# A change to a kernel

A Trainium2 kernel in Tile. Each change is traced through the code before it is run; then its result is given, and at the end why.

## The inputs

From the reference program:

~~~python
D_MODEL = 1024
BATCH = 1
SEQ = 256
DEPTH = 2
CTX_LEN = 256
GRID_W = 64
S5_WIDTH = 512
S5_GROUP = 16
S5_GROUPS = S5_WIDTH // S5_GROUP
S5_STATE = 64
DT_MIN = 1e-3
DT_MAX = 1e-1
MLA_HEADS = 8
MLA_NOPE = 64
MLA_ROPE = 32
MLA_V = 64
MLA_Q_RANK = 384
MLA_KV_RANK = 256
MLA_SCALE = (MLA_NOPE + MLA_ROPE) ** -0.5
WIN_Q_HEADS = 8
WIN_KV_HEADS = 2
WIN_GROUP = WIN_Q_HEADS // WIN_KV_HEADS
WIN_HEAD_DIM = 64
WINDOW = 128
BLOCK = 128
WIN_SCALE = WIN_HEAD_DIM ** -0.5
N_BRANCH = 3
BRANCH_WIDTH = 512
N_EXPERTS = 16
EXPERT_FF = 1024
CAPACITY_FACTOR = 2
ROPE_BASE = 10000.0
LN_EPS = 1e-6
NEG_INF = -1e30
ALPHA = (2 * DEPTH) ** 0.25
BETA = (8 * DEPTH) ** -0.25
IN_SIZES = (S5_WIDTH, MLA_Q_RANK, MLA_KV_RANK, MLA_ROPE,
            WIN_Q_HEADS * WIN_HEAD_DIM, WIN_KV_HEADS * WIN_HEAD_DIM, WIN_KV_HEADS * WIN_HEAD_DIM,
            N_BRANCH * D_MODEL)
D_IN = sum(IN_SIZES)
IN_POINTS = tuple(int(p) for p in np.cumsum(IN_SIZES)[:-1])
~~~

The reference program's inputs, by name, type and shape:

~~~text
x: float32 [1, 256, 1024]
c: float32 [1, 1024]
ctx: float32 [1, 256, 1024]
c_ctx: float32 [1024]
w_ada: float32 [2, 1024, 6144]
b_ada: float32 [2, 6144]
w_in: float32 [2, 1024, 5024]
s5_lam_re: float32 [2, 2, 32, 64]
s5_lam_im: float32 [2, 2, 32, 64]
s5_log_dt: float32 [2, 2, 32]
s5_b_re: float32 [2, 2, 32, 64, 16]
s5_b_im: float32 [2, 2, 32, 64, 16]
s5_c_re: float32 [2, 2, 32, 16, 64]
s5_c_im: float32 [2, 2, 32, 16, 64]
s5_d: float32 [2, 512]
s5_w_glu: float32 [2, 512, 512]
s5_b_glu: float32 [2, 512]
mla_q_norm: float32 [2, 384]
mla_w_uq: float32 [2, 384, 768]
mla_kv_norm: float32 [2, 256]
mla_w_ukv: float32 [2, 256, 1024]
win_sink: float32 [2, 8]
w_branch: float32 [2, 3, 512, 1024]
w_out: float32 [2, 1024, 1024]
ln1_g: float32 [2, 1024]
ln1_b: float32 [2, 1024]
ln2_g: float32 [2, 1024]
ln2_b: float32 [2, 1024]
w_router: float32 [2, 1024, 16]
w_gate: float32 [2, 16, 1024, 1024]
w_up: float32 [2, 16, 1024, 1024]
w_down: float32 [2, 16, 1024, 1024]
~~~

## The kernel

This version passes the check below. Parts that the changes do not touch are left out, as marked.

~~~python
import math
import numpy as np
import concourse.bass as bass
from concourse import mybir
F32 = mybir.dt.float32
F32R = mybir.dt.float32r
AF = mybir.ActivationFunctionType
OP = mybir.AluOpType
AX = mybir.AxisListType
PSUM = bass.MemoryType.PSUM
D = 1024
KT = 8
# ... lines 13 to 84 left out
class Arena:
# ... lines 86 to 90 left out
    def alloc(self, name, want, low=False):
# ... lines 92 to 94 left out
        while i < self.n:
            if self.stamp[i] is None:
# ... lines 97 to 99 left out
            while j < self.n and self.stamp[j] is not None:
                j += 1
            for at in range(i, j - need + 1):
                edge = (at == i) + (at + need == j)
                key = (0, -at) if low == "top" else (0, at) if low else (max(self.stamp[at:at + need]), -edge, -at)
                if best is None or key < best[0]:
                    best = (key, at)
            i = j
        if best is None:
# ... lines 109 to 127 left out
    def free(self, *names):
        self.t += 1
        for name in names:
            at, need = self.live.pop(name)
            self.stamp[at:at + need] = [self.t] * need
            self.used -= need
class Net:
# ... lines 135 to 139 left out
    def buf(self, name, cols, low=False, at=None):
        return self.A.alloc(name, cols, low) if at is None else self.A.alloc_at(name, at, cols)
    def free(self, *names):
        self.A.free(*names)
    def rot(self, name, cols, n, low=False, at=None):
        bufs = [self.buf(f"{name}#{i}", cols, low, None if at is None else at + cols * i) for i in range(n)]
        at = [0]
        def nxt():
            at[0] += 1
            return bufs[(at[0] - 1) % n]
        return nxt
    def unrot(self, **names):
        for name, n in names.items():
            self.free(*[f"{name}#{i}" for i in range(n)])
    def ps(self, tag, shape=(128, 512)):
        bufs = {"mm": 2, "F": 1, "ad": 1, "tp": 2, "sc": 2}[tag]
        self.uid += 1
        return self.psum.tile(list(shape), F32, tag=tag, bufs=bufs, name=f"{tag}{self.uid}")
    def acc4(self):
        return [self.ps(tag) for tag in ("mm", "mm", "F", "ad")]
    def fill(self, *gens):
        self.fillq += gens
    def tick(self, us):
        self.debt += us
        while self.debt > 0 and self.fillq:
# ... lines 165 to 167 left out
    def step(self):
        try:
            us = next(self.fillq[0])
            self.debt -= us
            self.ada_debt += us * self.ADA[self.l]
        except StopIteration:
            self.fillq.pop(0)
        while self.adaq and self.ada_debt > 0:
            try:
                self.ada_debt -= next(self.adaq[0])
            except StopIteration:
                self.adaq.pop(0)
    def drain(self, ada=False):
        while self.fillq:
            self.step()
        while ada and self.adaq:
            for _ in self.adaq.pop(0):
                pass
# ... lines 186 to 188 left out
    def copy(self, out, in_, eng=None):
        if eng is None:
# ... lines 191 to 205 left out
    def dump(self, name, ap):
        if self.dbg is not None and (name in self.dbg or "*" in self.dbg):
# ... lines 208 to 261 left out
        for h in range(2):
            v.scalar_tensor_tensor(y[:, hs[h]], P[h], nm, gb[:, 0, hs[h]], op0=OP.add, op1=OP.mult)
        if not again:
            v.scalar_tensor_tensor(x, y, r, gb[:, 1], op0=OP.mult, op1=OP.add)
            return
        v.scalar_tensor_tensor(x, y, r, gb[:, 1], op0=OP.mult, op1=OP.add, accum_out=nm)
        v.tensor_scalar(nm, nm, -1.0 / D, None, op0=OP.mult)
        nc.scalar.activation(y, x, AF.Square, bias=nm, accum_out=sq)
        v.tensor_scalar(sq, sq, 1.0 / D, EPS, op0=OP.mult, op1=OP.add)
        self.pow_(r2, sq, self.mhalf)
        return nm, r2
    def ln_final(self, out, x, nm, r2):
        nc = self.nc
        nb = self.small.tile([128, 1], F32, name="nbias", bufs=4)
        nc.vector.tensor_tensor(nb, nm, r2, op=OP.mult)
        nc.vector.tensor_scalar(out[:, 0:512], x[:, 0:512], nm, r2, op0=OP.add, op1=OP.mult)
        nc.scalar.activation(out[:, 512:], x[:, 512:], AF.Identity, bias=nb, scale=r2)
    def ada_start(self):
        nc = self.nc
        ct = self.small.tile([128, KT * 2], F32, name="ct", bufs=1)
        self.load(ct, self.ins["c2"])
        th = self.small.tile([128, KT * 2], F32, name="cth", bufs=1)
        nc.scalar.activation(th, ct, AF.Tanh, scale=0.5)
        nc.vector.memset(self.sc, 0.0)
        nc.vector.scalar_tensor_tensor(th, th, 1.0, ct, op0=OP.add, op1=OP.mult)
        nc.vector.tensor_scalar(self.sc.rearrange("p (k s) -> p k s", s=32)[:, :, 0:2],
                                th.rearrange("p (k s) -> p k s", s=2), 0.5, None, op0=OP.mult)
    def ada_first(self, l, own, tiles):
        nc = self.nc
        v = nc.vector
        bt, two = own[:, 512:528].rearrange("p (m k) -> p m k", m=2), own[:, 528:530]
        v.tensor_scalar(bt[:, 1], bt[:, 1], 1.0, None, op0=OP.add)
        v.tensor_reduce(two, self.c("idn").rearrange("p (j s) -> p s j", j=4)[:, 0:2], axis=AX.X, op=OP.add)
        scv = self.sc.rearrange("p (k s) -> p k s", s=32)
        for b in range(KT):
            pt = self.ps("sc")
            for r in range(2):
                for j in range(4):
                    k = 4 * r + j
                    self.mm(pt[32 * j:32 * j + 32, 0:256], scv[:, k, :], tiles[b][:, 256 * k:256 * k + 256], r == 0, r == 1)
            R = own[:, 256 * (b % 2):256 * (b % 2) + 256]
            self.copy(R, pt[:, 0:256], "v")
            for m in range(2):
                self.mm(pt[:, 256 + 2 * m:258 + 2 * m], R[:, 128 * m:128 * m + 128], two, True, True)
            v.tensor_tensor(self.modT[l % 2][:, 0:2, b], pt[:, 256:260].rearrange("p (m s) -> p m s", m=2),
# ... lines 307 to 317 stand in the diff
            ws = []
            for h in range(2):
                ws.append(self.astg())
                self.load(ws[h], src[k, :, 1024 * h:1024 * h + 1024])
            for h in range(2):
                for j in range(4):
                    i = self.mm(pt[32 * j:32 * j + 32, 256 * h:256 * h + 256], scv[:, k, :],
                                ws[h][:, 256 * j:256 * j + 256], k == 0 and h == 0, k == KT - 1)
                    if inorder or k == 0 and h + j:
                        self.tc.keep_in_program_order(i)
            yield 1.6
        nc.vector.tensor_tensor(R, pt, R, op=OP.add)
        tp = self.ps("tp")
        for b in range(4):
            self.tr(tp[:, b * 128:(b + 1) * 128], R[:, b * 128:(b + 1) * 128])
        tv = tp.rearrange("p (b jj jm s) -> p jj jm b s", b=4, jj=2, jm=2)
        for jj in range(2):
            m = 2 * g + jj
            dst = self.modT[l % 2][:, m].rearrange("p (jm b) s -> p jm b s", jm=2)
            self.nc.vector.tensor_copy(dst, tv[:, jj, :, :, 0:2])
            if m in (1, 4):
                nc.vector.tensor_scalar(self.modT[l % 2][:, m], self.modT[l % 2][:, m], 1.0, None, op0=OP.add)
        yield 0.0
    def mod_row(self, l, m, s, dst, scale=1.0):
        mt = self.modT[l % 2][:, m, :, s]
        parts = self.small.tile([128, 2, KT], F32R, name="modparts", bufs=1)
        self.put(parts, mt)
        for h in range(2):
            pt = self.ps("sc")
            for k in range(4):
                for r in range(2):
                    row = parts[:, r, 4 * h + k:4 * h + k + 1].to_broadcast([128, 128])
                    self.mm(pt[:, 128 * k:128 * k + 128], row, self.idnr, r == 0, r == 1)
            self.nc.scalar.activation(dst[:, h * 512:(h + 1) * 512], pt, AF.Copy, scale=scale)
    def split(self, hi, lo, src, pool=True):
        nc = self.nc
        nc.scalar.activation(hi, src, AF.Copy)
        self.n_sp = getattr(self, "n_sp", 0) + 1
        eng = nc.gpsimd if pool and self.n_sp % 3 == 0 else nc.vector
        eng.tensor_tensor(lo, src, hi.bitcast(F32), op=OP.subtract)
    def put(self, dst, src):
        self.nc.scalar.activation(dst[:, 0], src, AF.Copy)
        self.nc.vector.tensor_tensor(dst[:, 1], src, dst[:, 0].bitcast(F32), op=OP.subtract)
    def mm3(self, out, a, b, start, stop):
        (ah, al), (bh, bl) = a, b
# ... lines 363 to 368 left out
    def branch_parts(self, l, b, oT, q0):
# ... lines 370 to 378 left out
        self.free(f"o{b}_{l}")
        return eh, el
    def wload(self, src, a, n):
        st = self.stg()[:, :a * n].rearrange("p (a n) -> p a n", a=a)
        self.load(st, src)
        return st
    def wsplit(self, st, a, n, scale=None):
        h = a // 2
        parts = []
        for i in range(2):
            w = self.R.tile([128, 2, 512], F32R, name="wc", bufs=self.NWC)
            hi, lo = [w[:, r, :h * n].rearrange("p (a n) -> p a n", a=h) for r in range(2)]
            src = st[:, h * i:h * i + h]
            if scale is not None:
                self.n_sc = getattr(self, "n_sc", 0) + 1
                eng = self.nc.vector if self.n_sc % 2 == 0 else self.nc.gpsimd
                eng.tensor_tensor(src, src, scale[:, h * i:h * i + h], op=OP.mult)
            self.split(hi, lo, src, scale is None)
            parts += [(hi[:, k], lo[:, k]) for k in range(h)]
        def get(k, c=slice(None)):
            return parts[k][0][:, c], parts[k][1][:, c]
        return get
    def wchunk(self, src, a, n):
        return self.wsplit(self.wload(src, a, n), a, n)
    def modulated_split(self, l, x, in_place, step, stats):
        nc = self.nc
        mt = self.modT[l % 2]
        xns = {}
        for t in range(4):
            xns[t] = x[t] if in_place[t] else self.buf(f"xn{t}", D)
            if t in stats:
                self.ln_final(xns[t], x[t], *stats[t])
            else:
                self.ln_apply(xns[t], x[t], "va"[t % 2])
        step(None, None)
        hh, hl = [self.block(f"h{r}", F32R).rearrange("p (k n) -> p k n", k=KT) for r in range(2)]
        part = lambda k, c: (hh[:, k, c], hl[:, k, c])
        tmps = self.rot("htmp", 512, 3)
        units = [(k, s) for k in range(KT) for s in range(2)] if l == 0 else [(k, s) for s in range(2) for k in range(KT)]
        for u in range(0, 16, 2):
            (k, s), (k1, s1) = units[u:u + 2]
            next(self.first, None)
            if s1 and k1 > 2 and k1 % 2:
                step(part, (k1 - 3) // 2)
            tp, h = self.ps("tp"), tmps()
            for i, (k, s) in enumerate(units[u:u + 2]):
                for t in range(2):
                    self.tr(tp[:, 256 * i + 128 * t:256 * i + 128 * t + 128], xns[2 * s + t][:, k * 128:(k + 1) * 128])
            for i, (k, s) in enumerate(units[u:u + 2]):
                c = slice(256 * i, 256 * i + 256)
                scale, shift = mt[:, 1, k, s:s + 1], mt[:, 0, k, s:s + 1]
                nc.scalar.activation(hh[:, k, 256 * s:256 * s + 256], tp[:, c], AF.Identity, bias=shift, scale=scale)
                nc.vector.tensor_scalar(h[:, c], tp[:, c], scale, shift, op0=OP.mult, op1=OP.add)
            if s != units[u][1]:
                hi, lo = hh[:, k], hl[:, k]
            else:
                c = slice(256 * s, 256 * s + 256)
                h = h.rearrange("p (k n) -> p k n", k=2)
# ... lines 437 to 443 stand in the diff
    def s5_setup(self, l, S, NP):
        nc = self.nc
        v, g = nc.vector, nc.gpsimd
        S["rho"] = rho = self.small.tile([128, 32], F32, name="s5rho", bufs=1)
        S["fr"] = self.small.tile([128, 32], F32, name="s5fr", bufs=1)
        big = max(23 * 32, 256 * (NP + 1), 1024)
        ws, wt, used = self.buf("s5ws", big), self.buf("s5wt", 320 * NP + 1152), [0]
        def part(n):
            used[0] += n
            return wt[:, used[0] - n:used[0]]
        prm = part(96).rearrange("p (a n) -> p a n", a=3)
        self.load(prm, self.ins["s5_prm"][l])
        dsk = part(16)[:, 0:4]
        self.load(dsk, self.ins["s5_dk"][l])
        cb = [part(64 * NP).rearrange("p (r d j h) -> p r d j h", r=2, d=2, j=NP),
              part(64 * NP).rearrange("p (r d j h) -> p r d j h", r=2, d=2, j=NP)]
        def load_part(j0):
            for t, n in zip(cb, ("s5_b", "s5_c")):
                for r_ in range(2):
                    self.load(t[:, r_], self.ins[n][l].rearrange("p (r d j h) -> p r d j h", r=2, d=2, j=16)
                              [:, r_, :, j0:j0 + NP])
        n = [0]
        W = ws[:, 0:23 * 32]
        def t32():
            n[0] += 1
            return W[:, 32 * (n[0] - 1):32 * n[0]]
        lr, li, ld = prm[:, 0], prm[:, 1], prm[:, 2]
        keep = [lambda i: i]
        tt = lambda o, a, b, op: keep[0](v.tensor_tensor(o, a, b, op=op))
        gt = lambda o, a, b, op: keep[0](g.tensor_tensor(o, a, b, op=op))
        dt, x, mag, th, kk, r = t32(), t32(), t32(), t32(), t32(), t32()
        g.tensor_tensor(dt, self.econst.to_broadcast([128, 32]), ld, op=OP.pow)
        tt(x, lr, dt, OP.mult)
        g.tensor_tensor(mag, self.econst.to_broadcast([128, 32]), x, op=OP.pow)
        tt(th, li, dt, OP.mult)
        v.tensor_scalar(kk, th, 1.0 / TWO_PI, MAGIC, op0=OP.mult, op1=OP.add)
        v.tensor_scalar(kk, kk, MAGIC, None, op0=OP.subtract)
        v.scalar_tensor_tensor(r, kk, -C1, th, op0=OP.mult, op1=OP.add)
        v.scalar_tensor_tensor(r, kk, -C2, r, op0=OP.mult, op1=OP.add)
        v.scalar_tensor_tensor(r, kk, -C3, r, op0=OP.mult, op1=OP.add)
        v.tensor_scalar(r, r, 3.1415925, -3.1415925, op0=OP.min, op1=OP.max)
        sn, sh = t32(), t32()
        nc.scalar.activation(sn, r, AF.Sin)
        nc.scalar.activation(sh, r, AF.Sin, scale=0.5)
        cm1, ai, cmag, am1, ar = t32(), t32(), t32(), t32(), t32()
# ... lines 489 to 527 left out
        yield
# ... lines 529 to 545 left out
        kp = self.ps("sc")
        kpv = kp.rearrange("p (q d c) -> p q d c", q=4, d=2)
        CEf = [t.rearrange("p d j e h -> p d j (e h)") for t in CE]
        for j0 in range(0, 16, NP):
# ... lines 550 to 565 left out
            for d in range(2):
# ... lines 567 to 589 left out
                yield
# ... lines 591 to 605 left out
            yield
            BZ = ws[:, 0:128 * NP].rearrange("p (r d j c) -> p r d j c", r=2, d=2, j=NP)
            g.memset(BZ, 0.0)
            for g2 in range(2):
                rows = slice(64 * g2, 64 * g2 + 64)
                for r_ in range(2):
                    self.copy(BZ[rows, r_, :, :, 16 * g2:16 * g2 + 16], BB[rows, r_], "v" if r_ else "a")
# ... lines 613 to 620 left out
            yield
# ... lines 622 to 632 left out
        mps = [self.ps("sc") for _ in range(2)]
        for x_ in range(2):
            for s in range(4):
                for jp in range(2):
                    rows = slice(64 * jp, 64 * jp + 64)
                    mpv = mps[jp].rearrange("p (x q c) -> p x q c", x=2, q=4)
                    lo = (3 - s) * 16
                    self.mm(mpv[:, x_], sel[rows, s, x_, :], KXf[rows, :, lo:lo + 64], s == 0, s == 3)
        for jp in range(2):
            self.copy(MM[jp].rearrange("p x q c -> p (x q c)"), mps[jp])
        self.free("s5ws", "s5wt")
        self.dump(f"s5rho{l}", rho)
        yield
    def s5_product(self, l):
        src = lambda kc: self.w_in(l, 0, 512)[:, 2 * kc:2 * kc + 2]
        chunk = lambda kc: self.wsplit(self.early.pop(0) if self.early else self.wload(src(kc), 2, 512), 2, 512)
# ... lines 649 to 662 left out
    def s5_inputs(self, l, pts):
# ... lines 664 to 677 left out
        self.free("s5X")
        return U
    def s5_main(self, l, U, S, tick, full):
# ... lines 681 to 701 left out
        def turns(*bufs):
            at = [0]
            def nxt():
                at[0] += 1
                return bufs[(at[0] - 1) % len(bufs)]
            return nxt
# ... lines 708 to 716 left out
        angs = turns(*[part(516) for _ in range(1 if full else 2)])
# ... lines 718 to 733 left out
        def head(m):
            Z = Zb[m % NB]
            TC, TS = tabs[m]
            for d in range(2):
                V = self.ps("sc").rearrange("p (a r c) -> p a r c", a=2, r=2)
                us = slice(0, 128) if d == 0 else slice(64, 192)
                for r_ in range(2):
                    for (a, g2) in ((0, 0), (1, 1), (1, 0), (0, 1)):
                        rows = hi_ if g2 else lo_
                        self.mm(V[rows, a, r_], BM[r_][d][rows, 2 * m + a], U[rows, m, a, us], True, True)
# ... lines 744 to 771 left out
        def tail(m):
            St = Sb[m % NB]
            Yt = Ys()[:, :2 * NC].rearrange("p (a c) -> p a c", a=2)
            yv = [self.ps("mm") for _ in range(2)]
            jp, q = m % 2, m // 2
            def step(n, a, g2):
                rows = hi_ if g2 else lo_
                if n == 0:
                    self.mm(yv[a][rows, 0:NC], MM[jp][rows, a, q], U[rows, m, a, 128 - NC:128], True, False)
                else:
                    d, r_ = divmod(n - 1, 2)
                    e0 = 16 if d == 0 else 0
                    self.mm(yv[a][rows, 0:NC], CEf[r_][rows, d, 2 * m + a, e0:e0 + 64], St[rows, a, d, r_],
# ... lines 785 to 810 left out
        self.free("s5U", *parts)
        return Y
    def s5_glu(self, l, Y, full):
# ... lines 814 to 823 left out
        for f in range(4):
# ... lines 825 to 837 left out
            self.free("ga", "gy")
        self.free("s5Y")
        oT = self.buf(f"o0_{l}", 2048, low=True).rearrange("p (f n) -> p f n", f=4)
        for f in range(4):
            pt = self.ps("mm")
            for k in range(4):
                self.mm(pt[:, :N], wg[:, k, f * 128:(f + 1) * 128], G[:, k], k == 0, k == 3)
            tg = self.buf("gt", N)
            nc.scalar.activation(tg, pt[:, :N], AF.Tanh, scale=0.25, bias=bgl[:, f:f + 1])
# ... lines 847 to 849 left out
            self.free("gt")
        self.free("s5G", "wglu")
# ... lines 852 to 855 left out
    def proj_tok(self, l, h, full):
# ... lines 857 to 859 left out
        for Z, n in ((ZB, 416), (ZA, 384)):
            pts = self.acc4()
            for kc in range(4):
                ks = slice(2 * kc, 2 * kc + 2)
                st = self.stg()[:, :2 * n].rearrange("p (a n) -> p a n", a=2)
# ... lines 865 to 878 left out
    def rms(self, Z, tts, nf):
        nc = self.nc
        for t in tts:
# ... lines 882 to 885 left out
            self.free("sq")
# ... lines 887 to 903 left out
    def softmax(self, sc, P, scale, sink=None):
        nc = self.nc
        v = nc.vector
        na = int(sc.shape[1])
        st = self.small.tile([128, 8], F32, name="smst", bufs=6)
        mx, sm, ri = st[:, 0:na], st[:, 2:2 + na], st[:, 4:4 + na]
        if sink is None:
            v.tensor_reduce(mx, sc, axis=AX.X, op=OP.max)
            v.tensor_scalar(mx, mx, -scale, None, op0=OP.mult)
        else:
            v.tensor_reduce(mx, sc, axis=AX.X, op=OP.max)
# ... lines 915 to 919 left out
        for a in range(na):
            nc.scalar.activation(P[:, a], sc[:, a], AF.Exp, scale=scale, bias=mx[:, a:a + 1],
                                 accum_out=sm[:, a:a + 1])
        if sink is not None:
# ... lines 924 to 954 left out
    def mla_branch(self, l, Z, full, tick, early):
# ... lines 956 to 988 left out
        self.free("krsw")
# ... lines 990 to 997 left out
        for t in range(4):
            V[t] = self.buf(f"V{t}", 512, True)
            pt = self.ps("mm")
            for k in range(2):
                self.mm3(pt, at(kvT, k, slice(t * 128, t * 128 + 128)), w(k), k == 0, k == 1)
            self.copy(V[t], pt)
        self.free("KR", *[f"ZA{t}" for t in Z[0]], *[f"ZB{t}" for t in Z[1]])
        oT = self.buf(f"o1_{l}", 2048, low=True).rearrange("p (f n) -> p f n", f=4)
        self.softmax_buffers(full)
        tmps = self.rot("qat", 256, 2, True)
        for hp in range(4):
            st = self.stg().rearrange("p (a n) -> p a n", a=8)
# ... lines 1010 to 1028 left out
            for a in range(2):
                P = self.pl().rearrange("p (a n) -> p a n", a=2)
                for qt in range(2):
                    qc = 256 - q0 + qt * 128
                    sc = self.ps("sc")
                    self.mm3(sc[:, 0:256], two(QB[a], slice(qc, qc + 128)), two(KH[a], slice(0, 256)), True, True)
                    self.mm3(sc[:, 256:512], two(QA[a], slice(qt * 128, qt * 128 + 128)), two(KH[a], slice(256, 512)),
                             True, True)
                    self.softmax(sc[:, None, :], P[:, qt:qt + 1], MLA_SCALE)
# ... lines 1038 to 1041 left out
            if full:
                for a in range(2):
                    sc = self.ps("sc").rearrange("p (a n) -> p a n", a=2)
                    for qt in range(2):
                        self.mm3(sc[:, qt], two(QB[a], slice(qt * 128, qt * 128 + 128)), two(KH[a], slice(0, 256)),
                                 True, True)
                    P = self.pc().rearrange("p (a n) -> p a n", a=2)
                    self.softmax(sc, P, MLA_SCALE)
# ... lines 1050 to 1055 left out
        self.unrot(qat=2)
        self.free(*[f"V{t}" for t in range(4)])
# ... lines 1058 to 1060 left out
    def softmax_buffers(self, full):
        self.pl, self.ptl = self.rot("Pl", 1024, 3, True), self.rot("PTl", 1024, 2, True)
        if full:
            self.pc, self.ptc = self.rot("Pc", 512, 2, True), self.rot("PTc", 512, 2, True)
    def softmax_buffers_free(self, full):
        self.unrot(Pl=3, PTl=2)
        if full:
            self.unrot(Pc=2, PTc=2)
    def win_proj(self, l, h, full):
# ... lines 1070 to 1076 left out
        rows = [slice(0, 64), slice(64, 128)]
        def put_heads(dst, src):
            for a in range(2):
                nc.scalar.activation(dst[rows[a], a], src[rows[a]], AF.Copy)
                v.tensor_tensor(dst[rows[1 - a], a], src[rows[a]], dst[rows[a], a].bitcast(F32), op=OP.subtract)
        kf = self.buf("wkf", 512)
        def rope(dst, src, two=True):
            pp = self.ps("sc")
            for r in rows:
# ... lines 1086 to 1093 left out
            self.free("wr1", "wr2")
        pt = self.ps("F")
        w = self.wchunk(self.w_in(l, 1696, 1824), KT, 128)
        for k in range(KT):
            self.mm3(pt, w(k), h(k, slice(0, 512)), k == 0, k == KT - 1)
        kp = self.buf("wkp", 512)
        self.copy(kp, pt, "a")
# ... lines 1101 to 1108 left out
        for f in range(4):
            pt = self.ps("mm" if f % 2 == 0 else "F")
            w = self.wchunk(self.w_in(l, 1184 + f * 128, 1312 + f * 128), KT, 128)
            for k in range(KT):
                self.mm3(pt[:, q0:], w(k), h(k, slice(q0, 512)), k == 0, k == KT - 1)
            put_heads(QP[:, f], pt[:, q0:])
            self.copy(kp[:, 0:256], pt[:, 256:], "a")
            rope(QR[:, f], kp[:, 0:256])
        self.free("wkf", "wkp")
        return QP, QR, KW
    def win_branch(self, l, Z, QP, QR, KW, full, tick):
# ... lines 1120 to 1124 left out
        rows = [slice(0, 64), slice(64, 128)]
        def score(out, q, k, a, qc, kc, stop):
            self.mm(out, q[rows[a], a, qc], k[rows[a], 1 - a, kc], True, False)
            self.mm(out, q[:, a, qc], k[:, a, kc], False, stop)
        pv = lambda t: t.rearrange("p (a n) -> p a n", a=2)
        for hp in range(4):
            kv = hp // 2
            vals = [[Z[1][t][:, 288 + 64 * kv:352 + 64 * kv] for t in range(4)]] * 2
            Ps = [pv(self.pl()) for _ in range(2)]
            for qt in range(2):
# ... lines 1135 to 1137 left out
                sc = [self.ps("sc"), self.ps("sc")]
                for a in range(2):
                    score(sc[a][:, 0:256], QP[:, hp], KW[:, kv], a, qc, slice(0, 256), True)
                for a in range(2):
                    score(sc[a][:, 256:512], QR[:, hp], KW[:, kv], a, qs, slice(256, 512), False)
                for a in range(2):
                    self.mm(sc[a][:, off:off + 128], *((self.maskr, self.idnr) if qt else (self.idnr, self.maskr)), False, True)
                for a in range(2):
                    self.softmax(sc[a][:, None, :], Ps[a][:, qt:qt + 1], WIN_SCALE, sk[:, 2 * hp + a:2 * hp + a + 1])
# ... lines 1147 to 1149 left out
            if full:
                sc = [self.ps("sc").rearrange("p (a n) -> p a n", a=2) for _ in range(2)]
                for qt in range(2):
                    for a in range(2):
                        score(sc[a][:, qt], QP[:, hp], KW[:, kv], a, slice(qt * 128, qt * 128 + 128), slice(0, 256), True)
                for a in range(2):
                    Pc.append(pv(self.pc()))
                    self.softmax(sc[a], Pc[a], WIN_SCALE, sk[:, 2 * hp + a:2 * hp + a + 1])
# ... lines 1158 to 1171 left out
    def branch(self, l, b, d2, o, q0, use, tags="FF"):
# ... lines 1173 to 1175 left out
        for _ in range(self.FEED_BRANCH[l]):
            self.feed()
        for i in range(2):
# ... lines 1179 to 1183 left out
            yield 2.6 * (512 - q0) / 512
    def gates(self, l, h, b, TG, q0):
        for dt in range(KT):
            self.gate(l, h, b, dt, TG[:, dt], q0)
            yield 5.1 * (512 - q0) / 512
    def branches(self, l, b, o, mT, q0):
        def use(dt, pp):
            self.nc.vector.scalar_tensor_tensor(mT[:, dt], mT[:, dt], 1.0, pp, op0=OP.add, op1=OP.mult)
        for d2 in range(4):
            yield from self.branch(l, b, d2, o, q0, use)
    def gated(self, l, h, b, o, mT, q0, scale, tag="FF", TG=None, tags="FF"):
# ... lines 1195 to 1202 left out
        for d2 in range(4):
            for dt in (2 * d2, 2 * d2 + 1):
                if TG is None:
                    tgs[dt] = self.tgs()
                    self.gate(l, h, b, dt, tgs[dt], q0, tag[dt % 2])
                    yield 5.1 * (512 - q0) / 512
                else:
                    tgs[dt] = TG[:, dt]
            yield from self.branch(l, b, d2, o, q0, use, tags)
# ... lines 1212 to 1216 left out
    def out_proj(self, l, m, s, q0, m2, x):
        mh, ml = m
        wsrc = self.ins["w_out"][l].rearrange("(k p) n -> p k n", p=128)
        pts = [self.ps(tag) for tag in (("mm", "mm", "tp", "tp") if s else ("sc", "sc", "F", "ad"))]
# ... lines 1221 to 1224 left out
        for k in range(KT):
            w = self.wload(wsrc[:, k].rearrange("p (a n) -> p a n", a=2), 2, 512)
            for _ in range(self.FEED_OUT[l][k]):
# ... lines 1228 to 1235 left out
    def out_norm(self, l, pts, x, s, gb):
        st = self.norm
        for i in range(2):
            t = 2 * s + i
            st[t] = self.ln_affine(pts[2 * i:2 * i + 2], x[t], self.xn[t], gb, True, "va"[i])
            self.dump(f"x1_{l}_{t}", x[t])
# ... lines 1242 to 1252 left out
    def expert_ring(self, l):
# ... lines 1254 to 1270 left out
        def issue(n, behind=False):
            for _ in range(min(n, len(ready), 192 - at[0])):
# ... lines 1273 to 1275 left out
                name, ap = tiles[at[0]] = ready.pop(0)
# ... lines 1277 to 1280 left out
        def weight(i):
            while at[1] < i:
                name, ap = tiles.pop(at[1])
# ... lines 1284 to 1286 left out
                elif name in self.A.live:
                    self.free(name)
# ... lines 1289 to 1293 left out
    def router(self, l, wr, streams):
        v = self.nc.vector
        mt = self.modT[l % 2]
        pt = self.ps("sc")
# ... lines 1298 to 1303 left out
        for k in range(KT):
            self.mm(pt[:, 0:32 * ns], self.ones1.to_broadcast([128, 128]), rw[:, k].rearrange("p s a e -> p (s a e)"),
                    k == 0, k == KT - 1)
        row = self.buf("rrow", 64, True, self.T["rrow"])
        v.tensor_copy(row[:, 0:32 * ns], pt[:, 0:32 * ns])
        for n, s in enumerate(streams):
            self.rrow[s] = row[:, 32 * n:32 * n + 32].rearrange("p (a e) -> p a e", a=2)
    def scores(self, l, s, x, n, AFF, tags):
# ... lines 1312 to 1316 left out
        hts = self.rot("mht", 512, 2, at=self.T["mht"])
# ... lines 1318 to 1328 left out
        self.unrot(mht=2)
# ... lines 1330 to 1347 left out
        self.free("rls")
    def choose(self, l, AFF, NS):
# ... lines 1350 to 1378 left out
        self.free("raff", "rtk", "rrow", "rw")
# ... lines 1380 to 1385 left out
    def gather(self, l, xn, XS, g, ks=range(KT)):
# ... lines 1387 to 1389 left out
        for k in ks:
            pt = self.ps("F" if k % 2 else "ad")
            for n, s in streams:
                for i in range(2):
                    t = 2 * s + i
                    self.mm(pt[:, 128 * n:128 * n + 128], xn[t][:, k * 128:(k + 1) * 128],
                            self.OH[t].rearrange("p e c -> p (e c)"), i == 0, i == 1)
            for n, s in streams:
                src = pt[:, 128 * n:128 * n + 128].rearrange("p (e c) -> p e c", c=32)
# ... lines 1399 to 1404 left out
    def moe(self, l, x, xn, full, weight, XS, nxt):
# ... lines 1406 to 1410 left out
        M = 32 * NS
# ... lines 1412 to 1414 left out
        for e in range(16):
            xe = XS[e // 4 % 2][:, :, e % 4]
            gu = [self.ps("sc"), self.ps("sc")]
# ... lines 1418 to 1429 left out
            if e == 8:
                self.free(*[f"{n}{t}" for t in tts for n in ("mxn", "oh")])
                self.OH = {}
                if nxt is not None:
                    self.S = {}
                    self.setup = self.s5_setup(nxt, self.S, 4)
            elif e > 8 and nxt is not None:
                for _ in range(3):
                    next(self.setup, None)
            if e == 0:
                weight(8)
                m5, eth, eht = [self.buf(k, NF, at=self.T[k]) for k in ("m5", "eth", "eht")]
                pt = self.ps("mm")
                for c in range(CT):
                    for i in range(NS):
                        rows = slice(M * c + 32 * i, M * c + 32 * i + 32)
                        for k in range(NF // 128):
                            row = self.modT[l % 2][:, 5, c * (NF // 128) + k, i + 2 - NS:i + 3 - NS].to_broadcast([128, 32])
                            self.mm(pt[rows, 128 * k:128 * k + 128], row, self.c("idn"), True, True)
                self.copy(m5, pt[:, :NF], "a")
# ... lines 1450 to 1475 left out
            if e % 4 == 3:
# ... lines 1477 to 1480 left out
                for n in range(NS):
# ... lines 1482 to 1488 left out
                    scat = lambda pt, i, h, start: self.mm(pt, CM[:, i * 128:(i + 1) * 128], YS[n][:, halves[h]], start, True)
# ... lines 1490 to 1493 left out
                    if e < 15:
                        for i, t in enumerate(two):
                            for h, hs in enumerate(halves):
                                pt = self.ps(("F", "ad")[h])
                                scat(pt, i, h, True)
                                v.tensor_tensor(x[t][:, hs], x[t][:, hs], pt, op=OP.add)
                        continue
                    for i, t in enumerate(two):
                        pts[t] = [self.ps(tag) for tag in (("F", "ad"), ("sc", "sc"), ("tp", "tp"), ("mm", "mm"))[2 * n + i]]
# ... lines 1503 to 1509 left out
        self.free("m5", "rwt", "cm", *[f"ys{n}" for n in range(NS)], "eth", "eht", "slots")
        return pts
    def finish(self, l, x, pts, again):
        gb = self.ln_rows(l, 2)
        for t in pts:
            y = self.buf(f"yt{t}", D)
            self.stats[t] = self.ln_affine(pts[t], x[t], y, gb, again, "va"[t % 2])
            self.free(f"yt{t}")
            self.dump(f"x2_{l}_{t}", x[t])
        self.free("lngb")
    def build(self, layers=(0, 1), stop=None):
        tc, nc = self.tc, self.nc
        self.dbg_out = {}
        self.fillq, self.adaq, self.debt, self.ada_debt = [], [], 0.0, 0.0
        with tc.tile_pool(name="main", bufs=1) as main, \
                tc.tile_pool(name="small", bufs=1) as small, \
                tc.tile_pool(name="ps", bufs=1, space=PSUM) as psum:
            self.small, self.psum, self.main = small, psum, main
            self.sc = main.tile([128, KT * 32], F32, name="silu_c")
# ... lines 1529 to 1541 left out
            self.adarow = [self.buf(f"ada{i}", 512, low=True) for i in range(2)]
# ... lines 1543 to 1547 left out
            next(self.setup)
            self.stg = self.rot("stg", 1024, 4, True)
            own = self.buf("adafirst", 532)
            self.load(own[:, 512:528].rearrange("p (m k) -> p m k", m=2), self.ins["b_t"])
            for t in range(4):
                self.load(x[t], self.xin(t))
            tiles = []
            for i in range(3):
                big = self.block(f"big{i}", F32)
                tiles += [big[:, c:c + 2048] for c in range(0, int(big.shape[1]), 2048)]
            tiles += [self.block(f"extra{i}", F32)[:, 0:2048] for i in range(2)] + [late[:, 0:2048]]
            for k in range(KT):
                self.load(tiles[k], self.ins["w_ada"][layers[0], 0, k])
                if k in (1, 3):
                    kc = len(self.early)
                    self.early.append(self.wload(self.w_in(layers[0], 0, 512)[:, 2 * kc:2 * kc + 2], 2, 512))
            self.first = self.ada_first(layers[0], own, tiles)
            for l in layers:
                self.layer(l, x, 1 if l == 0 and 1 in layers else None)
            for t in (2, 3):
                self.load(self.out[0, (t - 2) * 128:(t - 1) * 128], x[t])
    def take_late(self, n):
        late = self.late = self.buf("late", 4096, at=self.LATE)
        bufs = [late[:, i:i + 1024] for i in range(4096 - 1024 * n, 4096, 1024)]
        if n < 4:
            self.adarow = [late[:, 0:512], late[:, 512:1024]]
        at = [0]
        def nxt():
            at[0] += 1
            return bufs[(at[0] - 1) % n]
        self.astg = nxt
        return late
    def xin(self, t):
        return self.ins["ctx" if t < 2 else "x"][0, (t % 2) * 128:(t % 2) * 128 + 128]
    def layer(self, l, x, nxt):
        tc, nc = self.tc, self.nc
        full = l == 0
        self.l = l
        q0 = 0 if full else 256
        N = 512 - q0
        with tc.tile_pool(name=f"parts{l}", bufs=1, reuse_waits="tile") as self.R:
            if l:
                self.stg = self.rot("stg", 1024, 3, at=20288)
            step, pts = self.s5_product(l)
# ... lines 1592 to 1597 stand in the diff
                nc.scalar.activation(self.round[:, 0:128], self.c("idn"), AF.Copy)
                nc.scalar.activation(self.round[:, 128:], self.A.at("round", 192), AF.Copy)
                self.free("round")
            U = self.s5_inputs(l, pts)
            for _ in self.setup:
                pass
            S = self.S
            Z = self.proj_tok(l, h, full)
# ... lines 1606 to 1612 stand in the diff
                tg2 = self.buf("tg2", KT * N, True).rearrange("p (k n) -> p k n", k=KT)
                self.fill(self.gates(l, h, 2, tg2, q0))
            Y = self.s5_main(l, U, S, 4.2 if full else 4.1, full)
            o0 = self.s5_glu(l, Y, full)
            self.drain()
            QP, QR, KW = self.win_proj(l, h, full)
            o0 = self.branch_parts(l, 0, o0, q0)
            if not full:
                weight, grow, self.feed = self.expert_ring(l)
                grow(blocks=[(self.block("big2", F32), 192), (self.block("extra1", F32)[:, 0:2048], 192)])
            self.fill(self.branches(l, 0, o0, mT, q0))
            self.tgs = self.rot("tg", N, 3, True)
            early = self.mla_early(l, Z, full)
            o2 = self.win_branch(l, Z, QP, QR, KW, full, 5.2 if full else 2)
            self.drain()
            o2 = self.branch_parts(l, 2, o2, q0)
            self.fill(self.gated(l, h, 2, o2, mT, q0, 0.25, TG=None if full else tg2))
            if not full:
                tg1 = self.buf("tg1", KT * N, True).rearrange("p (k n) -> p k n", k=KT)
                self.fill(self.gates(l, h, 1, tg1, q0))
            o1 = self.mla_branch(l, Z, full, 13 if full else 6.5, early)
            self.drain()
            o1 = self.branch_parts(l, 1, o1, q0)
            T = self.T = self.PLACES[l]
            if full:
                weight, grow, self.feed = self.expert_ring(l)
                grow(*T["E"], blocks=[(self.block(f"big{i}", F32), 100) for i in range(3)], hold=True)
            else:
                self.free("tg2")
                grow(T["E0"], blocks=[(self.block(f"h{r}", F32), 192) for r in range(2)])
                grow(T["E1"], blocks=[(self.block("big1", F32), 192)], hold=True)
                grow(*T["E2"], hold=True)
            self.fill(self.gated(l, h, 1, o1, mT, q0, 1.0, ("mm", "F"), TG=None if full else tg1,
                                 tags=("sc", "sc") if full else ("F", "mm")))
            self.drain(True)
            self.dump(f"modT{l}", self.modT[l % 2].rearrange("p m k s -> p (m k s)"))
            self.unrot(tg=3)
            if full:
                self.free("ada0", "ada1")
            else:
                self.free("tg1")
            if full:
                for t in range(4):
                    x[t] = self.buf(f"x{t}", D, at=D * ((t + 2) % 4))
                    self.load(x[t], self.xin(t))
# ... lines 1658 to 1662 left out
            self.free("mT", "late")
# ... lines 1664 to 1679 left out
            self.free("wr")
# ... lines 1681 to 1683 left out
            self.unrot(stg=4 if full else 3)
            if full:
                grow(*T["F1"], blocks=[(self.block(f"extra{r}", F32)[:, 0:2048], 160) for r in range(2)])
                grow(blocks=[(self.block(f"h{r}", F32), 192) for r in range(2)])
            else:
                grow(*T["F1"], blocks=[(self.block("extra0", F32)[:, 0:2048], 192), (self.block("big0", F32), 192)])
            self.feed = lambda: None
        with tc.tile_pool(name=f"late{l}", bufs=1, reuse_waits="tile") as pool:
            NS = 2 if full else 1
            xs = pool.tile([128, 2048 * NS], F32, name="xs")
            XS = xs.rearrange("p (g k e c) -> p g k e c", g=2, k=KT, e=4)
            XS = [XS[:, g] for g in range(2)]
            grow(blocks=[] if full else [(pool.tile([128, 2048], F32, name="more"), 192)],
                 single=[xs[:, 2048:]] if full else [])
            self.free(*[f"m2{s}" for s in m2])
            grow(*T["F2"])
            AFF = self.buf("raff", 64 * NS, at=T["raff"]).rearrange("p (t s e) -> p t s e", t=2, s=NS)
            nc.gpsimd.memset(AFF, 0.0)
            for s in ((1, 0) if full else (1,)):
                self.out_norm(l, pts[s], x, s, gb)
                if s == 2 - NS:
                    self.free("lngb")
                    grow(*T["F3"])
                tags = ("sc", "sc", "F", "ad") if NS == 1 or not s else ("tp", "tp")
                self.scores(l, s, x, s + NS - 2, AFF, tags)
            self.free(*[f"x{t}" for t in tts])
            grow(*T["F4"])
            self.choose(l, AFF, NS)
            grow(*T["F5"])
            pts = self.moe(l, x, self.xn, full, weight, XS, nxt)
            self.T = {}
            tts = (0, 1, 2, 3) if full else (2, 3)
            self.free(*[n for n in self.A.live if n[0] in "EF"])
            self.take_late(3)
            self.finish(l, x, pts, nxt is not None)
    ARENA_COLS = 27456
    LATE = 23360
    BLOCKS = dict(h0=4096, h1=4096, big0=4096, big1=4096, big2=2048, extra0=2064, extra1=2064)
    PLACES = [dict(E=((21312, 172), (19264, 172), (17152, 160)), E3=((15104, 160),), raff=9216, wr=9344, rls=9472, rw=9600,
                   rrow=10112, slots=10240, mxn=(10496, 11520, 12544, 13568), oh=14592, lngb1=23360, m2=25408, mht=8192,
                   eth=23360, eht=23872, m5=24384, rwt=24896, cm=25152, ys=25408,
                   F1=((4096, 192), (6144, 192)), F2=(), F3=(), F4=((0, 0), (2048, 0)), F5=((8192, 192),)),
              dict(E0=(7168, 192), E1=(13312, 192), E2=((15360, 192), (9216, 192), (11264, 192)),
                   E3=((2048, 192), (5120, 192)),
                   raff=19200, wr=18944, rls=19072, rw=19264, rrow=19520, slots=18688, mxn=(17408, 4096), oh=18432,
                   lngb1=23360, m2=24384, mht=20288, eth=23360, eht=23616, m5=23872, rwt=24128, ys=24384, cm=18944,
# ... lines 1730 to 1735 stand in the diff
    f = lambda n: np.ascontiguousarray(np.asarray(inputs[n]))
    a = {}
    for n in ("x", "ctx", "w_in", "s5_w_glu", "win_sink", "w_branch", "w_out", "ln1_g", "ln1_b",
              "ln2_g", "ln2_b", "w_router"):
        a[n] = f(n)
    for n in ("w_gate", "w_up", "w_down"):
        a[n] = f(n).reshape(DEPTH, N_EXP, 4, 2, 128, D).swapaxes(3, 4).reshape(DEPTH, N_EXP, 4, 128, 2 * D)
    c, cc = f("c").reshape(D), f("c_ctx").reshape(D)
    a["c2"] = np.stack([cc.reshape(KT, 128), c.reshape(KT, 128)], -1).transpose(1, 0, 2).reshape(128, KT * 2)
    a["w_ada"] = f("w_ada").reshape(DEPTH, KT, 128, 3, 4, 2, 256).transpose(0, 3, 1, 2, 5, 4, 6).reshape(DEPTH, 3, KT, 128, 2048).copy()
    a["w_ada"][0, 0] = f("w_ada")[0].reshape(KT, 128, 6, KT, 128)[:, :, 0:2].transpose(3, 1, 0, 2, 4).reshape(KT, 128, 2048)
    a["b_t"] = f("b_ada")[0].reshape(6, KT, 128)[0:2].transpose(2, 0, 1)
    b = f("b_ada").reshape(DEPTH, 3, 4, 1, 512)
    a["b_rep"] = np.broadcast_to(b, (DEPTH, 3, 4, 32, 512)).reshape(DEPTH, 3, 128, 512)
    def states(t):
        t = t.reshape(DEPTH, 2, 16, 2, 64)
        return t.transpose(0, 3, 4, 1, 2).reshape(DEPTH, 128, 32)
    ld = np.broadcast_to(f("s5_log_dt")[..., None], (DEPTH, 2, 32, 64))
    a["s5_prm"] = np.stack([states(f("s5_lam_re")), states(f("s5_lam_im")), states(ld)], 2)
    def rows(re, im):
        t = np.stack([re, im], 1).reshape(DEPTH, 2, 2, 16, 2, 64, 16)
        return t.transpose(0, 4, 5, 1, 2, 3, 6).reshape(DEPTH, 128, 2, 2, 16, 16)
    a["s5_b"] = rows(f("s5_b_re"), f("s5_b_im")).reshape(DEPTH, 128, 1024)
    a["s5_c"] = rows(f("s5_c_re").swapaxes(-1, -2), f("s5_c_im").swapaxes(-1, -2)).reshape(DEPTH, 128, 1024)
    a["s5_dk"] = f("s5_d").reshape(DEPTH, 4, 128).transpose(0, 2, 1)
    a["s5_bg"] = f("s5_b_glu").reshape(DEPTH, 4, 128).transpose(0, 2, 1)
    qn = f("mla_q_norm").reshape(DEPTH, 3, 128)
    kn = f("mla_kv_norm").reshape(DEPTH, 2, 128)
    a["mla_gain"] = np.concatenate([qn, kn], 1).transpose(0, 2, 1)
    uq = f("mla_w_uq").reshape(DEPTH, 384, 8, 96)
    nope, rope = uq[..., :64], np.concatenate([uq[..., 64:96], uq[..., 80:96], uq[..., 64:80]], -1)
    odd = (np.arange(8) % 2 == 1)[:, None]
    a["w_uqx"] = np.concatenate([np.where(odd, rope, nope), np.where(odd, nope, rope)], -1).reshape(DEPTH, 384, 1024)
    kv = f("mla_w_ukv").reshape(DEPTH, 256, 8, 2, 64)
    a["w_ukvp"] = kv.transpose(0, 1, 3, 2, 4).reshape(DEPTH, 256, 1024)
    a["const"] = _CONST
    a["round"] = _ROUND[0]
    a["sel"] = _SEL[0]
    return {k: np.ascontiguousarray(v) for k, v in a.items()}
def _program(arrays, dbg=None, layers=(0, 1), **tckw):
    tckw.setdefault("schedule_with_timeline_sim", True)
    import concourse.bacc as bacc
    import concourse.tile as tile
    nc = bacc.Bacc("TRN2", target_bir_lowering=False, num_devices=1, dynamic_dma_scratch_size=64)
# ... lines 1780 to 1786 left out
def kernel(**inputs):
    from concourse.bass_utils import run_bass_kernel_spmd
    arrays = _prepare(inputs)
    nc, _ = _program(arrays)
    r = run_bass_kernel_spmd(nc, [{"in_" + n: v for n, v in arrays.items()}], core_ids=[0])
    return r.results[0]["out_0"]
~~~

## The check

Each version is built for the chip and then run in the instruction-level simulator with its race detector on. The run must end, and the outputs must be finite and agree with the reference within bounds. A version can fail by a data race, a semaphore race, a deadlock, NaN or inf, wrong values, a read of memory that it has not written, or a refusal by the build. The simulator fills memory that was never written with NaN and refuses most reads of bytes that still belong to an earlier tile. Tile gives a tile its slot at its first write; tiles of one tag take their slots in the order in which the code first writes them, while other ready work may be reordered; a deadlock over slots is found when the kernel is built. The race detector takes semaphore waits and drains, with what follows from them, as order. Queue order serves between TensorE's matmuls and transposes, except in the row-tile case below; on another engine it does not order a compute instruction's write after an earlier compute instruction's read, whatever the distance. It also counts as data races, when nothing orders them, two engines on one PSUM bank and 32-partition quadrant, reads included; two matmuls from different row tiles of one tiling mode into one bank and quadrant; and two Pool instructions in which different Q7 cores both read or both write the same 16 partitions, the cores being counted from each operand's start partition. A wait on an engine's compute instruction covers its earlier compute instructions. Most reads of SBUF or PSUM bytes last written under another tensor's name are refused, padding included.

## Change 1, to the kernel above

~~~diff
--- before.py
+++ after.py
@@ -307,11 +307,27 @@
                             bt[:, :, b, None].to_broadcast([128, 2, 2]), op=OP.add)
             yield
         self.free("adafirst")
-    def ada_group(self, l, g, inorder=False):
-        nc = self.nc
-        R = self.adarow[(l + g) % 2]
+    def ada_behind(self, l):
+        stg = self.astg
+        self.astg = self.rot("ast", 1024, 10)
+        rows = [self.buf(f"adar{i}", 512) for i in range(2)]
+        gens = [self.ada_group(l, g, True, "sc", rows[g - 1]) for g in (1, 2)]
+        for n in self.BEHIND:
+            for _ in range(n):
+                while gens and next(gens[0], None) is None:
+                    gens.pop(0)
+            yield
+        for g in gens:
+            for _ in g:
+                pass
+        self.unrot(ast=10)
+        self.free("adar0", "adar1")
+        self.astg = stg
+    def ada_group(self, l, g, inorder=False, tag="ad", R=None):
+        nc = self.nc
+        R = self.adarow[(l + g) % 2] if R is None else R
         self.load(R, self.ins["b_rep"][l, g])
-        pt = self.ps("ad")
+        pt = self.ps(tag)
         scv = self.sc.rearrange("p (k s) -> p k s", s=32)
         src = self.ins["w_ada"][l, g]
         for k in range(KT):
@@ -437,7 +453,8 @@
                 hi, lo = hh[:, k - 1:k + 1, c], hl[:, k - 1:k + 1, c]
             (nc.gpsimd if u % 4 else nc.vector).tensor_tensor(lo, h, hi.bitcast(F32), op=OP.subtract)
         step(part, 3)
-        next(self.first, None)
+        for _ in self.first:
+            pass
         self.unrot(htmp=3)
         self.free(*[f"xn{t}" for t in range(4) if not in_place[t]])
         return part
@@ -1592,6 +1609,8 @@
             if full:
                 self.load(self.const[:, 128:], self.ins["const"][:, 128:])
                 self.load(self.buf("round", 192), self.ins["round"])
+            if not full:
+                self.first = self.ada_behind(l)
             h = self.modulated_split(l, x, [full or t < 2 for t in range(4)], step, self.stats)
             self.free(*[f"x{t}" for t in range(4 if full else 2)])
             if full:
@@ -1606,7 +1625,7 @@
             if full:
                 self.adaq += [self.ada_group(l, 1), self.ada_group(l, 2)]
             if nxt is not None:
-                self.adaq += [self.ada_group(nxt, g) for g in range(3)]
+                self.adaq += [self.ada_group(nxt, 0)]
             mT = self.buf("mT", KT * N, True, 12416 if full else None).rearrange("p (k n) -> p k n", k=KT)
             self.fill(self.gates(l, h, 0, mT, q0))
             if not full:
@@ -1730,6 +1749,7 @@
                    F1=((21312, 192),), F2=((25408, 192),), F3=(), F4=((0, 0),), F5=((19264, 192),))]
     NWC = 4
     ADA = [1.0, 0.4]
+    BEHIND = (0, 0, 2, 3, 3, 3, 3, 2)
     FEED_OUT = [[0, 1] * 4, [0, 1] * 4]
     FEED_BRANCH = [0, 1]
 def _prepare(inputs):
~~~

### Trace

1. The hunks in order.
 - `ada_behind`, new generator: arena names `ast#0..9` (1024 columns each) and `adar0`, `adar1` (512 each). It swaps `self.astg`, builds two `ada_group` generators, and frees everything at the end.
 - `ada_group`: gains `tag="ad"` and `R=None`. The PSUM bank comes from `tag`; the bias row may be passed in.
 - `modulated_split`: one last `next(self.first, None)` becomes a full drain.
 - `layer`: for layer 1, `self.first = self.ada_behind(l)` before the split.
 - `adaq`: layer 0 queues only group 0 of layer 1, not groups 0 to 2.
 - `BEHIND = (0, 0, 2, 3, 3, 3, 3, 2)`.

2. Trip counts. The split's loop `for u in range(0, 16, 2)` calls `next(self.first, None)` eight times, and `BEHIND` has eight entries, each followed by one `yield`. The first call allocates and advances nothing; the third advances group 1 by two k-steps. `BEHIND` sums to 16.
 `ada_group` yields 1.6 eight times and then 0.0 once, so two groups give 18 yields. The test is `is None`, so 0.0 does not count as exhaustion. After 2+3+3 advances group 1 has done its eight k-steps. The next entry's first advance runs its tail (yield 0.0), the second exhausts it, pops it and starts group 2 at k=0, and the third does k=1. Two more entries, 3 and 2, bring group 2 to k=6. The final drain runs `for g in gens: for _ in g`, which does k=7 and the tail. Both groups therefore finish before the frees.

3. Layer 0's use of the altered drain. `ada_first` yields once per b, eight times, and its ninth resume runs `self.free("adafirst")`. The old single `next` did this and so does the drain. No change there.

4. Are modulation values read before they are written? `m = 2 * g + jj`: group 0 gives m 0 and 1, group 1 gives 2 and 3, group 2 gives 4 and 5. Layer 1's split reads `mt[:, 1, k, s:s + 1]` and `mt[:, 0, k, s:s + 1]` only, which come from group 0, still queued in layer 0 and forced by `self.drain(True)`. Printed readers of larger m are `self.modT[l % 2][:, 5, ...]` in `moe` and the out-projection and router paths, which come after the split. The fourth to sixth rows are thus written first. The `+1.0` for `m in (1, 4)` still runs once per m.

5. Is the late-bound `self.astg` right? The group body calls `self.astg()` when resumed, hence after the swap to `rot("ast", 1024, 10)`. Could another `ada_group` run meanwhile and use these buffers? `adaq` was emptied by `self.drain(True)` in layer 0, and layer 1 adds nothing because `nxt` is None and `full` is false. At the end `self.astg = stg` restores the old one. Group 1 takes 16 buffers (two per k), so the ring of ten is reused from the eleventh load. Each reuse is a DMA write after matmul reads of the same arena bytes, which the framework tracks and guards with a semaphore.

6. PSUM. Tag `sc` has two buffers. Group 1 holds one across eight k-steps and group 2 then takes the other. Why not `ad`? If layer 1's `pts` come from `acc4`, it holds `("mm", "mm", "F", "ad")` until `s5_inputs`, so `ad` would block; `sc` avoids that. The lines of `s5_product` that pick the tags are left out. In layer 0 `ada_first` rotates through `sc` during the same split, eight times, so `sc` is likely not held by the product. Layer 0's last experts put results in `("sc", "sc")`; `finish` reads them all before layer 1 begins. The `sc` order in code is then old results, group 1, group 2, and none waits on a later one.

7. Tag `tp` has two buffers, used by the split for pairs and once by each group's tail. A tail allocates, transposes four blocks and copies out inside one resume, before the split's next `tp`. Each tile's reads depend only on earlier work, so the ring cannot close into a cycle.

8. Accumulation bits. Start is `k == 0 and h == 0` for each of four column tiles j. The Trainium skill's PSUM page says a `first_mm` clears the whole 2 KiB bank in the quadrants written. Thus j's first write at h=0 clears columns 256 to 511 also, and h=1 with no start overwrites there. That needs h=0 before h=1 per quadrant. `if inorder or k == 0 and h + j` keeps these in program order, and `inorder=True` extends this to every k. No other group lies open in that bank, since a live tile owns it. All matmuls have K=128, so there is no row-tile conflict; only column tiles differ.

9. Does forced program order risk a cycle? The matmuls wait for DMA into `ast` and those DMAs wait for earlier matmuls. Program order satisfies both, as `self.load` precedes its matmuls and a reused buffer was read in earlier trips. No cycle appears.

10. Operands. `tensor_tensor(R, pt, R)` has one PSUM input and one SBUF input on VectorE, both from partition 0. `R` is loaded whole, [128, 512], before it is read. Transposes read all of `R`, and the bank's 4 × 32 partitions × 512 columns are all written. Each is legal and initialised.

11. Arena space, the tight one. `ARENA_COLS` is 27456. In layer 1 at the first `next`: `late` 4096 at 23360; `stg` 3 × 1024 at 20288; `x0..x3` at `D * ((t + 2) % 4)`, 4096 in all from 0; `xn2`, `xn3` 2048; `htmp` 1536. That makes 14848. The additions are 10240 + 1024 = 11264, total 26112, leaving 1344 columns (5376 bytes per partition).
 Are `s5ws` and `s5wt` still live? The printed yields of `s5_setup` with NP=4 are 1, then 4 per pass over four passes, then 1: 18. Seven experts (9 to 15) advance it three times each, 21, so its `self.free("s5ws", "s5wt")` has been met unless left-out lines yield more. The setup results may lie in the blocks: inferred sizes of 4096, 5120 and 1024 add up to big0 + big1 + big2 = 10240. The lines that place them are left out, so this is inference.

12. Can fragmentation refuse it? The free span is 4096 to 20288, 16192 columns, holding 2048 + 1536 + 10240 + 1024 = 14848. `alloc` picks by oldest stamp, then edge. An `xn` or `htmp` placed off a 1024 boundary could strand pieces, and only 2368 may be lost while the ten 1024-wide buffers are placed; the 512-wide rows fit leftovers. The actual stamps depend on lines left out, so this remains a possible refusal, not a shown one.

13. Later placement. All new names are freed before `htmp` and `xn`, so the live set afterwards is as before. Only the stamps differ, which may move later non-low buffers. Fixed positions such as `T["E0"]` at 7168 require free bytes; low allocations do not use stamps. Nothing printed shows a conflict.

14. Weighing. The data flow, ordering, banks and counts all close. The riskiest new access is group 1's accumulation in an `sc` bank held across the split, closed by `if inorder or k == 0 and h + j` and by the separate tag. What remains is arena fragmentation at build, with about 1.3K columns of slack. The forecast is that the version passes, with a build refusal as the main alternative.

Verdict before the run: it passes the check (chance of passing: 77 in 100).

### Result

The version passed the check. It also gave the right result on a Trainium2 chip.

## Why change 1 passed

A near version read memory that it had not written, or went out of bounds:

~~~text
RuntimeError: Attempt to read data for sbuf tensor modT1_66 (id: 8) accessed memory that's uninitialized
~~~

From that version to this one:

~~~diff
--- before.py
+++ after.py
@@ -1610,4 +1610,6 @@
                 self.load(self.const[:, 128:], self.ins["const"][:, 128:])
                 self.load(self.buf("round", 192), self.ins["round"])
+            if not full:
+                self.first = self.ada_behind(l)
             h = self.modulated_split(l, x, [full or t < 2 for t in range(4)], step, self.stats)
             self.free(*[f"x{t}" for t in range(4 if full else 2)])
~~~

The easiest place to break is who still writes rows 2 to 5 of layer 1's modulation table. The change cuts what layer 0 queues for layer 1 to `self.adaq += [self.ada_group(nxt, 0)]`, and `m = 2 * g + jj` gives group 0 only m 0 and 1. Layer 1 adds nothing to that queue, because `full` is false and `nxt` is None.

The line that keeps it right is `self.first = self.ada_behind(l)`. It creates `for g in (1, 2)`, which write m 2 to 5. Eight calls of `next(self.first, None)` and then `for _ in self.first:` run both groups to their end before `modulated_split` returns. Later reads such as `self.modT[l % 2][:, 5, ...]` in `moe` then find written bytes, while the split itself reads only m 0 and 1.

The near version lacks only that line. There `self.first` is still layer 0's `ada_first`, already drained, so both loops over it do nothing and groups 1 and 2 never run. Its message names `modT1_66`, accessed while uninitialized, which fits `modT[l % 2]` with l = 1. The message does not name the read, but it must touch m 2 to 5, since group 0 writes m 0 and 1 in both versions. The deciding rule, that the simulator refuses most reads of unwritten bytes, comes from the check and this message.

The trace in hindsight. Steps 2 and 4 decided it: the drain finishes both groups, and no printed reader of m 2 to 5 comes before. Step 4 has one false count, "The fourth to sixth rows are thus written first": groups 1 and 2 write m 2 to 5, the third to sixth rows. The other recounts agree: 18 yields of two groups, 18 printed yields of the setup against 21 advances, 26112 columns with 1344 left. Steps 6, 11 and 12 rested on left-out lines of `s5_product`, `s5_setup` and the allocator; the block sizes in step 11 were a guess. The pass settles the doubt of steps 12 and 13: the arena places every buffer.

To carry over. When a change moves producers of parts of a table from a queue to a generator, list which index each remaining producer writes, and check that a line starts the new generator and another runs it to its end before the first read.
